# A change to a kernel

A Trainium2 kernel in raw Bass for eight cores. Each change is traced through the code before it is run; then its result is given, and at the end why.

## The inputs

From the reference program:

~~~python
D_MODEL = 1024
BATCH = 1
SEQ = 512
DEPTH = 1
GRID_W = 64
CTX_LEN = 256
N_HEADS = 8
QK_NOPE_DIM = 128
ROPE_DIM = 64
V_HEAD_DIM = 128
QK_HEAD_DIM = QK_NOPE_DIM + ROPE_DIM
Q_LORA_RANK = 256
KV_LORA_RANK = 128
ROPE_BASE = 10000.0
ATTN_SCALE = QK_HEAD_DIM ** -0.5
Q_BLOCK = 128
POOL_WINDOWS = (2, 4, 8, 16)
POOL_GROUPS = 4
POOL_WIDTH = D_MODEL
POOL_GROUP_DIM = POOL_WIDTH // POOL_GROUPS
N_BRANCHES = 2
KV_IN = KV_LORA_RANK + ROPE_DIM
Q_OFF = KV_IN
POOL_OFF = Q_OFF + Q_LORA_RANK
GATE_OFF = POOL_OFF + POOL_WIDTH
IN_WIDTH = GATE_OFF + N_BRANCHES * D_MODEL
PEER_HEADS = 8
N_KEYS = 128
N_EXPERTS = N_KEYS * N_KEYS
PEER_QDIM = 256
PEER_HALF = PEER_QDIM // 2
PEER_TOPK = 16
TOKEN_CHUNK = 128
EPS = 1e-6
kernel_name = "hybrid_mla_pool_peer_dit_block"
_drawn_inputs = setup_inputs
def setup_inputs(seed: int = 0) -> dict:
    key = jax.random.key(seed)
    ks = jax.random.split(key, 22)
    f32 = jnp.float32
    def nrm(k, shape, scale):
        return jax.random.normal(k, shape, f32) * scale
    def gain(k, shape):
        return 1.0 + 0.1 * jax.random.normal(k, shape, f32)
    return {
        "x": nrm(ks[0], (BATCH, SEQ, D_MODEL), 1.0),
        "c": nrm(ks[1], (BATCH, D_MODEL), 1.0),
        "ctx": nrm(ks[2], (BATCH, CTX_LEN, D_MODEL), 1.0),
        "c_ctx": nrm(ks[3], (D_MODEL,), 1.0),
        "w_ada": nrm(ks[4], (DEPTH, D_MODEL, 6 * D_MODEL), 0.5 * D_MODEL ** -0.5),
        "b_ada": nrm(ks[5], (DEPTH, 6 * D_MODEL), 0.01),
        "g_mix_pre": gain(ks[6], (DEPTH, D_MODEL)),
        "g_mix_post": gain(ks[7], (DEPTH, D_MODEL)),
        "g_ffn_pre": gain(ks[8], (DEPTH, D_MODEL)),
        "g_ffn_post": gain(ks[9], (DEPTH, D_MODEL)),
        "w_in": nrm(ks[10], (DEPTH, D_MODEL, IN_WIDTH), D_MODEL ** -0.5),
        "g_q_lora": gain(ks[11], (DEPTH, Q_LORA_RANK)),
        "w_uq": nrm(ks[12], (DEPTH, Q_LORA_RANK, N_HEADS * QK_HEAD_DIM), Q_LORA_RANK ** -0.5),
        "g_kv_lora": gain(ks[13], (DEPTH, KV_LORA_RANK)),
        "w_ukv": nrm(ks[14], (DEPTH, KV_LORA_RANK, N_HEADS * (QK_NOPE_DIM + V_HEAD_DIM)), KV_LORA_RANK ** -0.5),
        "w_pool": nrm(ks[15], (DEPTH, POOL_GROUPS, POOL_GROUP_DIM, POOL_GROUP_DIM), POOL_GROUP_DIM ** -0.5),
        "pool_scale": gain(ks[16], (DEPTH, POOL_WIDTH)),
        "w_out": nrm(ks[17], (DEPTH, D_MODEL, D_MODEL), D_MODEL ** -0.5),
        "peer_wq": nrm(ks[18], (DEPTH, D_MODEL, PEER_HEADS * PEER_QDIM), D_MODEL ** -0.5),
        "peer_keys": nrm(ks[19], (DEPTH, 2, N_KEYS, PEER_HALF), PEER_HALF ** -0.5),
        "peer_u": nrm(ks[20], (DEPTH, N_EXPERTS, D_MODEL), D_MODEL ** -0.5),
        "peer_v": nrm(ks[21], (DEPTH, N_EXPERTS, D_MODEL), D_MODEL ** -0.5),
    }
def setup_inputs(seed=0):
    import zlib
    import numpy as np
    out = dict(_drawn_inputs(seed))
    spreads = {}
    factors = {'g_q_lora': 3.154}
    for name, (base, spread) in spreads.items():
        noise = np.random.default_rng([zlib.crc32(name.encode()), seed]).standard_normal(out[name].shape)
        drawn = base * np.exp(spread * noise) if base else spread * noise
        out[name] = __import__('jax').numpy.asarray(drawn.astype(out[name].dtype))
    for name, factor in factors.items():
        out[name] = (out[name] * factor).astype(out[name].dtype)
    return out
~~~

## The kernel

This version passes the check below. Parts that the changes do not touch are left out, as marked.

~~~python
import concourse.bass as bass
from concourse import mybir
from contextlib import ExitStack
F32 = mybir.dt.float32
U32 = mybir.dt.uint32
ALU = mybir.AluOpType
ACT = mybir.ActivationFunctionType
AX = mybir.AxisListType
CORES = 8
P = 128
D = 1024
KC = D // P
T = 512
C = 256
KEYS = T + C
KT = KEYS // P
LT = T // P
OWN = T // CORES
PAD = 8
SPAN = OWN + 2 * PAD
MINE = slice(PAD, PAD + OWN)
H = 8
LAT = 128
ROPE = 64
KV_W = LAT + ROPE
QDIM = 192
SCALE = float(QDIM) ** -0.5
WINDOWS = (2, 4, 8, 16)
PH = 8
HG = PH // 2
NK = 128
TOPK = 16
SLOTS = HG * TOPK
EPS = 1e-6
CHUNK = 2 * D
QUARTER = P // 4
LOWEST = -3.0e38
COLS = {"b_ada": 48, "g_mix_pre": KC, "g_mix_post": KC, "g_ffn_pre": KC, "g_ffn_post": KC,
        "g_q": 2, "g_kv": 1, "eps": 1, "quarter": 2}
COL_AT = {}
# ... lines 41 to 44 left out
NCOLS = _n
TABLES = {"fold": 2 * OWN, "iota": TOPK, "rot_cos": LT * ROPE, "rot_sin": LT * ROPE, "rot_q": 2 * ROPE,
          "inv_count": len(WINDOWS) * OWN, "inside": SPAN}
TAB_AT = {}
# ... lines 49 to 52 left out
NTAB = _n
_ORDER = ("ada_mix*8 w_lora w_gate*2 uq*2 ada_rows uk w_gate*2 ada_rows w_gate*2 ada_rows w_gate*2 ada_rows "
          "ada_rows w_poolx*2 ada_rows w_poolx*2 ada_rows uv w_pool ada_rows w_out*2 ada_rows w_out*2 ada_rows*3 wq*8 "
          "ada_rows*4")
def _stream():
    seen, stream = {}, []
    for item in _ORDER.split():
        name, _, n = item.partition("*")
        for _ in range(int(n or 1)):
            stream.append((name, seen.get(name, 0), "dve" if name == "ada_rows" else "pe"))
            seen[name] = seen.get(name, 0) + 1
    return stream
STREAM = _stream()
AT = {(n, i): at for at, (n, i, _) in enumerate(STREAM)}
ROUTE_BEFORE = [0, 4, 16, 32]
AT_ONCE = SLOTS - 6
def _use_count(at):
    return sum(1 for _, _, e in STREAM[:at + 1] if e == STREAM[at][2])
class Steps:
    def __init__(self, eng, sem):
        self.eng, self.sem, self.n = eng, sem, 0
    def add(self, ins):
        ins.then_inc(self.sem, 1)
        self.n = self.n + 1
    def sync(self):
        self.eng.wait_ge(self.sem, self.n)
    def link(self, ins):
        self.add(ins)
        self.sync()
def build(nc, a, out):
    ctx = ExitStack()
    with ctx:
        arena_bytes = nc.sbuf_bytes_remaining // 64 * 64
        ctx.enter_context(nc.sbuf_tensor("arena", [P, arena_bytes // 4], F32))
        base = nc.sbuf_base - arena_bytes
        class Region:
            def __init__(self, at):
                self.at = at
            def __call__(self, name, shape, dt=F32):
                n = 4
                for s in shape[1:]:
                    n *= s
                n = (n + 31) // 32 * 32
                assert self.at + n <= arena_bytes, (name, self.at + n, arena_bytes)
                t = nc.alloc_sbuf_tensor_at(name, list(shape), dt, offset=base + self.at)
                self.at += n
                return t
        sb = Region(0)
# ... lines 101 to 111 left out
        modf_raw = sb("modf_raw", [P, 4 * KC])
        modf = sb("modf", [P, 4 * KC])
        gcol_mix = sb("gcol_mix", [P, KC])
        gcol_ffn = sb("gcol_ffn", [P, KC])
        a_ffn = sb("a_ffn", [P, KC])
        gq_scaled = sb("gq_scaled", [P, 2])
        spare = sb("spare", [P, 3])
        kv_ss = sb("kv_ss", [P, KT])
        kv_std = sb("kv_std", [P, KT])
        kv_rs = sb("kv_rs", [P, KT])
        nmax = sb("nmax", [P, 4])
        rsum = sb("rsum", [P, 4])
        rinv = sb("rinv", [P, 4])
        tok_std = sb("tok_std", [P, OWN])
        tok_rs = sb("tok_rs", [P, OWN])
        o_ss = sb("o_ss", [P, 1])
        o_std = sb("o_std", [P, 1])
        o_rs = sb("o_rs", [P, 1])
        x_own = sb("x_own", [P, KC, OWN])
        x_mid = sb("x_mid", [P, KC, OWN])
        hfd = sb("hfd", [P, KC, 2, OWN])
        hf_tok = sb("hf_tok", [P, D])
        idx = sb("idx", [P, SLOTS], U32)
        dot = sb("dot", [P, SLOTS])
        gel = sb("gel", [P, SLOTS])
        gate = sb("gate", [P, HG, TOPK])
        gsum = sb("gsum", [P, HG])
        grec = sb("grec", [P, HG])
        diag = [sb(f"diag{b}", [P, OWN]) for b in range(4)]
        EARLY = sb.at
        x_t = sb("x_t", [P, KC, KEYS])
        LATE_END = sb.at
        START = sb.at
        w_kv = sb("w_kv", [P, KC, KV_W])
        w_kva = sb("w_kva", [P, KC, 2, KV_W])
        START_END = sb.at
# ... lines 148 to 174 left out
        RING_AT = sb.at
        sb = Region(p_t_start)
        sq_x = [sb(f"sq_x{b}", [P, KEYS]) for b in range(2)]
        sb = Region(silu_bc_start)
# ... lines 179 to 185 left out
        sb = Region(START)
# ... lines 187 to 190 left out
        sb = Region(kv_start)
# ... lines 192 to 196 left out
        sb = Region(EARLY)
# ... lines 198 to 201 left out
        sb = Region(EARLY)
        y_tok = sb("y_tok", [P, D // 2])
        y_sq = sb("y_sq", [P, KC, OWN])
        xm_part = sb("xm_part", [P, OWN])
        y_n = sb("y_n", [P, KC, OWN])
        q_tok = [sb(f"q_tok{b}", [P, 2, P]) for b in range(2)]
        q_t = [sb(f"q_t{b}", [P, 2, P]) for b in range(2)]
        s_sb = [sb(f"s_sb{b}", [P, 2, NK]) for b in range(HG)]
        s_work = sb("s_work", [P, 2, NK])
        cand = sb("cand", [P, TOPK, TOPK])
        cand_work = sb("cand_work", [P, TOPK * TOPK])
        top = sb("top", [P, 2, TOPK])
        top_i = sb("top_i", [P, 2, TOPK], U32)
        best = sb("best", [P, TOPK])
        pos = sb("pos", [P, TOPK], U32)
        pos_half = sb("pos_half", [P, 2, TOPK], U32)
        pick = sb("pick", [P, 2, TOPK, TOPK])
        sel = sb("sel", [P, 2, TOPK])
        x_mid_tok = y_tok
        idx_last = [sb(f"idx_last{n}", [P, 1], U32) for n in range(2)]
        gcol_row = sb("gcol_row", [P, D // 2])
        gcol_diag = Region(START)("gcol_diag", [P, KC, P])
        assert sb.at <= LATE_END
        sb = Region(RING_AT)
        RING = (arena_bytes - RING_AT) // (4 * CHUNK)
        ring = [sb(f"ring{b}", [P, CHUNK]) for b in range(RING)]
        ps = ctx.enter_context(nc.psum_tensor("ps", [P, 8, 512], F32))
        def bank(n, w=512):
            return ps[:, n, 0:w]
        def banks2(n, w):
            return ps[:, n:n + 2, :].rearrange("p a b -> p (a b)")[:, 0:w]
        def tiles(n, w=OWN):
            return ps[:, n, 0:KC * w].rearrange("p (k t) -> p k t", t=w)
        def col(name, n=0):
            return cols[:, COL_AT[name] + n:COL_AT[name] + n + 1]
        def colv(name):
            return cols[:, COL_AT[name]:COL_AT[name] + COLS[name]]
        def table(name):
            return tab[:, TAB_AT[name]:TAB_AT[name] + TABLES[name]]
        def chunk(name, i, parts):
            w = a[name].shape[2]
            return ring[AT[name, i] % RING][:, 0:w].rearrange("p (a b) -> p a b", a=parts)
        def sem(name):
            return ctx.enter_context(nc.semaphore(name))
# ... lines 246 to 248 left out
        x_in = [sem(f"x_in{i}") for i in range(4)]
        ring_in = [sem(f"ring_in{b}") for b in range(RING)]
        rows_in = [sem(f"rows_in{b}") for b in range(RING)]
        pe_used, dve_used, v_used = sem("pe_used"), sem("dve_used"), sem("v_used")
        dve_step, act_step, pool_step = sem("dve_step"), sem("act_step"), sem("pool_step")
        ones_ready, silu_ready, silu_row_done = map(
# ... lines 255 to 274 left out
        h_pool_ready, pool_tok_ready, pool_turned, pooled_ready = map(
            sem, ("h_pool_ready", "pool_tok_ready", "pool_turned", "pooled_ready"))
        gates_ready, gp_ready, mrg_tok_ready, mrg_turned, mrg_ready = map(
            sem, ("gates_ready", "gp_ready", "mrg_tok_ready", "mrg_turned", "mrg_ready"))
        y_tok_ready, y_turned = sem("y_tok_ready"), sem("y_turned")
        y_sq_ready, y_sum_done, y_std_ready, x_mid_ready = map(
            sem, ("y_sq_ready", "y_sum_done", "y_std_ready", "x_mid_ready"))
        xm_part_ready = sem("xm_part_ready")
        xm_sq_ready, xm_sum_done, xm_std_ready = map(sem, ("xm_sq_ready", "xm_sum_done", "xm_std_ready"))
        hf_ready, hf_turned, hf_tok_ready = sem("hf_ready"), sem("hf_turned"), sem("hf_tok_ready")
        q_tok_ready, q_turned = sem("q_tok_ready"), sem("q_turned")
        gcol_ready, gdiag_ready, final_rows_done, final_rows_ready = map(
            sem, ("gcol_ready", "gdiag_ready", "final_rows_done", "final_rows_ready"))
        q_t_ready, sc_done, sc_copied = sem("q_t_ready"), sem("sc_done"), sem("sc_copied")
        logits_ready, gate_exp, idx_ready = sem("logits_ready"), sem("gate_exp"), sem("idx_ready")
        idx_last_ready, v_last_in = sem("idx_last_ready"), sem("v_last_in")
        dot_ready, gelu_ready, diag_ready = sem("dot_ready"), sem("gelu_ready"), sem("diag_ready")
        o_sq_ready, o_sum_done, o_std_ready, out_ready, out_stored = map(
            sem, ("o_sq_ready", "o_sum_done", "o_std_ready", "out_ready", "out_stored"))
        NCH = len(STREAM)
        def wait_free(eng, at):
            before = at - RING
            if before < 0:
                return
            if before >= NCH:
                eng.wait_ge(v_used, before - NCH + 1)
            else:
                eng.wait_ge(pe_used if STREAM[before][2] == "pe" else dve_used, _use_count(before))
        def wait_chunk(eng, name, i):
            at = AT[name, i]
            eng.wait_ge(ring_in[at % RING], 16 * (at // RING + 1))
        def wait_used(eng, name, i):
            eng.wait_ge(pe_used, _use_count(AT[name, i]))
        block = ctx.enter_context(nc.Block())
        @block.sync
        def _(sp):
            sp.dma_start(cond[:, :, :], a["cond"]).then_inc(cond_in, 16)
            sp.dma_start(ident[:, :], a["ident"]).then_inc(ident_in, 16)
            for at, (name, i, _) in enumerate(STREAM):
                if at < 4:
                    sp.dma_start(x_t[:, 2 * at:2 * at + 2, :], a["x_t"][:, 2 * at:2 * at + 2, :]).then_inc(x_in[at], 16)
                if at == 1:
                    sp.dma_start(w_kv[:, :, :], a["w_kv"]).then_inc(kv_w_in, 16)
                wait_free(sp, at)
                w = a[name].shape[2]
                sp.dma_start(ring[at % RING][:, 0:w], a[name][i]).then_inc(ring_in[at % RING], 16)
            for n in range(2):
                w = slice(n * D // 4, (n + 1) * D // 4)
                sp.wait_ge(out_ready, n + 1)
                sp.dma_start(out[:, w], x_mid_tok[:, w]).then_inc(out_stored, 16)
            sp.wait_ge(out_stored, 32)
        @block.gpsimd
        def _(pool):
            step = Steps(pool, pool_step)
            g = nc.gpsimd
            g.memset(ones[:, :], 1.0).then_inc(ones_ready, 1)
            g.memset(silu[:, :, :], 0.0).then_inc(silu_cleared, 1)
            for i in range(4):
                pool.wait_ge(x_in[i], 16)
            step.link(g.tensor_copy(x_own[:, :, :], x_t[:, :, MINE]))
            pool.wait_ge(table_in, 16)
            pool.wait_ge(h_ready, KC)
            pool.wait_ge(kv_done, 1)
            inside = table("inside").unsqueeze(1).to_broadcast([P, KC, SPAN])
            inv = table("inv_count").rearrange("p (g t) -> p g t", t=OWN)
            step.link(g.tensor_tensor(h_in[:, :, :], h_own[:, :, :], inside, ALU.mult))
            step.link(g.tensor_tensor(win[0][:, :, 1:SPAN], h_in[:, :, 0:SPAN - 1], h_in[:, :, 1:SPAN], ALU.add))
            lo, hi, sh, cur = 1, SPAN, 1, 0
            for n in range(len(WINDOWS)):
                step.link(g.tensor_tensor(h_pool[:, n, :, :], win[cur][:, :, MINE],
                                          inv[:, n, :].unsqueeze(1).to_broadcast([P, KC, OWN]), ALU.mult))
                g.tensor_tensor(h_pool[:, n, :, :], h_pool[:, n, :, :], h_in[:, :, MINE],
                                ALU.subtract).then_inc(h_pool_ready, 1)
                if n < len(WINDOWS) - 1:
                    nl, nh = lo + sh, hi - sh
                    step.link(g.tensor_tensor(win[1 - cur][:, :, nl:nh], win[cur][:, :, nl - sh:nh - sh],
                                              win[cur][:, :, nl + sh:nh + sh], ALU.add))
                    lo, hi, sh, cur = nl, nh, 2 * sh, 1 - cur
            pool.wait_ge(gates_ready, 2)
            pool.wait_ge(scale_in, 16)
            g.tensor_tensor(gates[:, 1, :], gates[:, 1, :], scale_row[:, :], ALU.mult).then_inc(gp_ready, 1)
            for s in range(SLOTS):
                at = NCH + s
                if s == SLOTS // 2:
                    pool.wait_ge(gcol_ready, 1)
                    g.tensor_tensor(gcol_diag[:, :, :], ident[:, :].unsqueeze(1).to_broadcast([P, KC, P]),
                                    gcol_ffn[:, :].unsqueeze(2).to_broadcast([P, KC, P]), ALU.mult).then_inc(gdiag_ready, 1)
                if s % 8 == 0:
                    pool.wait_ge(idx_ready, s // 8 + 1)
                wait_free(pool, at)
                if s == SLOTS - 1:
                    break
                g.indirect_dma_start(out=ring[at % RING][:, :], out_offset=None, in_=a["experts"],
                                     in_offset=bass.IndirectOffsetOnAxis(ap=idx[:, s:s + 1], axis=0),
                                     ).then_inc(rows_in[s % RING], 16)
            halves = a["experts"].rearrange("e (t d) -> (e t) d", t=2)
            pool.wait_ge(idx_last_ready, 2)
            for n, rows_of in enumerate((rows_in[s % RING], v_last_in)):
                g.indirect_dma_start(out=ring[at % RING][:, n * D:(n + 1) * D], out_offset=None, in_=halves,
                                     in_offset=bass.IndirectOffsetOnAxis(ap=idx_last[n][:, :], axis=0),
                                     ).then_inc(rows_of, 16)
        @block.scalar
        def _(act):
            step = Steps(act, act_step)
            f = nc.scalar.activation
            act.dma_start(cols[:, :], a["cols"]).then_inc(cols_in, 16)
            act.wait_ge(ones_ready, 1)
            f(spare[:, 0:1], ones[:, 0:1], ACT.Silu)
            act.wait_ge(cond_in, 16)
            act.wait_ge(silu_cleared, 1)
            f(silu[:, :, 0:2], cond[:, :, :], ACT.Silu).then_inc(silu_ready, 1)
            f(spare[:, 1:2], ones[:, 0:1], ACT.Sqrt)
            def square(k):
                act.wait_ge(x_in[k // 2], 16)
                if k >= 2:
                    act.wait_ge(sq_used, k - 1)
                f(sq_x[k % 2][:, :], x_t[:, k, :], ACT.Square).then_inc(sq_ready, 1)
            def mod_copy(k):
                wait_used(act, "ada_mix", k)
                if k >= 2:
                    act.wait_ge(mod_done, k - 1)
                f(mod_row[k % 2][:, :], bank(5 + k % 2, 2 * P), ACT.Copy).then_inc(mod_rows_ready, 1)
            def modulate(k):
                act.wait_ge(xn_ready, 1)
                act.wait_ge(a_mix_ready, k + 1)
                f(h_own[:, k, :], h_own[:, k, :], ACT.Identity, scale=a_mix[:, k, 0:1],
                  bias=modc[:, k, 0, 0:1]).then_inc(h_ready, 1)
# ... lines 402 to 426 left out
            for at in (0, QUARTER):
                f(shift_kv[at:at + 1, 0:LAT], ps[at:at + 1, 2, 2 * KV_W:2 * KV_W + LAT], ACT.Copy).then_inc(shift_kv_ready, 1)
                f(shift_kv[at:at + 1, LAT:], ps[at:at + 1, 3, 2 * KV_W:2 * KV_W + ROPE], ACT.Copy).then_inc(shift_kv_ready, 1)
            wait_used(act, "w_lora", 0)
            f(cq_tok[:, :], bank(0, P), ACT.Copy).then_inc(cq_tok_ready, 1)
            act.wait_ge(cq_turned, 1)
            f(cq_sq[:, :, :], bank(1, 2 * OWN).rearrange("p (a t) -> p a t", t=OWN), ACT.Square).then_inc(cq_sq_ready, 1)
            for t in range(KT):
                act.wait_ge(kv_copied, t // 2 + 1)
# ... lines 436 to 446 left out
            def prob_exp(qt):
                act.wait_ge(max_ready, qt + 1)
                f(prob[qt][:, :], banks2(2 * (qt % 2), KEYS), ACT.Exp, bias=nmax[:, qt:qt + 1],
                  accum_out=rsum[:, qt:qt + 1]).then_inc(exp_ready, 1)
            def pt_copy(qt):
                act.wait_ge(pt_turned, qt + 1)
                f(p_t[:, :, qt * P:(qt + 1) * P], banks2(4, KEYS).rearrange("p (k q) -> p k q", q=P),
                  ACT.Copy).then_inc(pt_even, 1)
# ... lines 455 to 471 left out
            act.wait_ge(y_turned, 1)
            f(y_sq[:, :, :], tiles(5), ACT.Square).then_inc(y_sq_ready, 1)
            act.wait_ge(y_sum_done, 1)
            f(tok_std[:, :], bank(6, OWN), ACT.Sqrt, scale=1.0 / D, bias=col("eps")).then_inc(y_std_ready, 1)
            act.wait_ge(x_mid_ready, 1)
            f(y_sq[:, :, :], x_mid[:, :, :], ACT.Square).then_inc(xm_sq_ready, 1)
            act.wait_ge(xm_sum_done, 1)
            f(tok_std[:, :], bank(7, OWN), ACT.Sqrt, scale=1.0 / D, bias=col("eps")).then_inc(xm_std_ready, 1)
            def route_copies(hg):
                wait_used(act, "wq", 2 * hg + 1)
                f(q_tok[hg % 2][:, :, :], bank(2 + hg % 2, 2 * P).rearrange("p (a t) -> p a t", t=P),
                  ACT.Copy).then_inc(q_tok_ready, 1)
                act.wait_ge(q_turned, hg + 1)
                f(q_t[hg % 2][:, :, :], bank(4 + hg % 2, 2 * P).rearrange("p (a t) -> p a t", t=P),
                  ACT.Copy).then_inc(q_t_ready, 1)
                act.wait_ge(sc_done, hg + 1)
                f(s_sb[hg][:, :, :], bank(6 + hg % 2, 2 * NK).rearrange("p (a n) -> p a n", n=NK),
                  ACT.Copy).then_inc(sc_copied, 1)
            def gate_e(hg):
                act.wait_ge(logits_ready, hg + 1)
                f(gate[:, hg, :], gate[:, hg, :], ACT.Exp, accum_out=gsum[:, hg:hg + 1]).then_inc(gate_exp, 1)
            route_copies(0)
            act.wait_ge(hf_turned, 1)
            f(hf_tok[:, :], banks2(0, D), ACT.Copy).then_inc(hf_tok_ready, 1)
            route_copies(1)
            route_copies(2)
            route_copies(3)
            for s in range(SLOTS):
                if s in ROUTE_BEFORE:
                    gate_e(ROUTE_BEFORE.index(s))
                act.wait_ge(dot_ready, s + 1)
                f(gel[:, s:s + 1], dot[:, s:s + 1], ACT.Gelu).then_inc(gelu_ready, 1)
                if s == SLOTS - 8:
                    act.wait_ge(final_rows_done, 1)
                    f(x_mid_tok[:, :], bank(4), ACT.Copy).then_inc(final_rows_ready, 1)
                    f(gcol_row[:, :], bank(5), ACT.Copy).then_inc(final_rows_ready, 1)
            f(spare[:, 2:3], col("eps"), ACT.Sqrt)
            act.wait_ge(v_used, SLOTS)
            f(y_sq.rearrange("p k t -> p (k t)"), bank(2), ACT.Square, accum_out=o_ss[:, :]).then_inc(o_sq_ready, 1)
            act.wait_ge(o_sum_done, 1)
            f(o_std[:, :], bank(3, 1), ACT.Sqrt, scale=1.0 / D, bias=col("eps")).then_inc(o_std_ready, 1)
        @block.vector
        def _(dve):
            step = Steps(dve, dve_step)
            v = nc.vector
            bada = colv("b_ada")
            def per_token(t):
                return t.unsqueeze(1).to_broadcast([P, KC, OWN])
            def per_feature(t):
                return t.unsqueeze(2).to_broadcast([P, KC, OWN])
            dve.wait_ge(silu_ready, 1)
            v.tensor_copy(silu_bc[:, :, :], silu[:, :, 0:1].to_broadcast([P, KC, P])).then_inc(silu_spread, 1)
            dve.wait_ge(silu_row_done, 1)
            v.tensor_copy(silu_row[:, :], banks2(2, D)).then_inc(silu_row_ready, 1)
            dve.wait_ge(cols_in, 16)
            for k in range(KC):
                dve.wait_ge(mod_done, k + 1)
                both = bada[:, 0:2 * KC].rearrange("p (w k) -> p w k", w=2)[:, :, k:k + 1].to_broadcast([P, 2, 2])
                v.tensor_tensor(modc[:, k, :, :], ps[:, 7, 0:4].rearrange("p (w s) -> p w s", w=2),
                                both, ALU.add).then_inc(mod_copied, 1)
                dve.wait_ge(mod_copied, k + 1)
# ... lines 533 to 536 left out
                for s in range(2):
                    v.tensor_scalar(w_kva[:, k, s, :], w_kv[:, k, :], a_mix[:, k, s:s + 1], None,
                                    ALU.mult).then_inc(w_kva_ready, 1)
                if k == 4:
                    dve.wait_ge(x_std_ready, 1)
                    step.link(v.reciprocal(own_rs[:, :], x_std[:, 0:SPAN]))
                    dve.wait_ge(x_std_turned, 1)
                    step.add(v.reciprocal(x_rs[:, :], ps[:, 1, C:C + KT]))
                    v.tensor_tensor(h_own[:, :, :], x_t[:, :, 0:SPAN], own_rs[:, :].unsqueeze(1).to_broadcast([P, KC, SPAN]),
                                    ALU.mult).then_inc(xn_ready, 1)
            step.link(v.tensor_scalar(gq_scaled[:, :], colv("g_q"), SCALE, None, ALU.mult))
            def mod_rows(i):
                if i == 0:
                    dve.wait_ge(silu_row_ready, 1)
                wait_chunk(dve, "ada_rows", i)
                rows = chunk("ada_rows", i, 2)
                for n in range(2):
                    m = 2 * i + n
                    ins = v.scalar_tensor_tensor(out=rows[:, n, :], in0=rows[:, n, :], scalar=1.0, in1=silu_row[:, :],
                                                 op0=ALU.mult, op1=ALU.mult, accum_out=modf_raw[:, m:m + 1])
                    if n == 0:
# ... lines 558 to 560 left out
            def mod_vector(n):
                dve.wait_ge(dve_used, 4 * n + 4)
                step.sync()
                at = slice(n * KC, (n + 1) * KC)
                step.link(v.tensor_tensor(modf[:, at], modf_raw[:, at], bada[:, (2 + n) * KC:(3 + n) * KC], ALU.add))
                return modf[:, at]
# ... lines 567 to 575 left out
            def pairs(t):
                return t.rearrange("p t (a h f) -> p t a h f", a=2, h=2)
# ... lines 578 to 608 left out
            wait_used(dve, "uk", 0)
            v.tensor_scalar(q_lat[:, :], bank(0), col("g_kv"), None, ALU.mult).then_inc(q_lat_ready, 1)
            def row_max(qt):
                dve.wait_ge(s_done, qt // 2 + 1)
                v.tensor_reduce(nmax[:, qt:qt + 1], banks2(2 * (qt % 2), KEYS), AX.X, ALU.max,
                                negate=True).then_inc(max_ready, 1)
            def norm_rows(qt):
                dve.wait_ge(exp_ready, qt + 1)
                step.link(v.reciprocal(rinv[:, qt:qt + 1], rsum[:, qt:qt + 1]))
                v.tensor_scalar(prob[qt][:, :], prob[qt][:, :], rinv[:, qt:qt + 1], None, ALU.mult).then_inc(prob_ready, 1)
            def pt_copy(qt):
                dve.wait_ge(pt_turned, qt + 1)
                v.tensor_copy(p_t[:, :, qt * P:(qt + 1) * P],
                              banks2(4, KEYS).rearrange("p (k q) -> p k q", q=P)).then_inc(pt_odd, 1)
# ... lines 623 to 635 left out
            dve.wait_ge(o_lat_done, 1)
            v.tensor_scalar(o_lat[:, :], bank(0), col("g_kv"), None, ALU.mult).then_inc(o_lat_ready, 1)
            for i in range(4, 7):
                mod_rows(i)
# ... lines 640 to 656 left out
            dve.wait_ge(xm_sq_ready, 1)
            v.tensor_reduce(xm_part[:, :], y_sq.rearrange("p k t -> p t k"), AX.X, ALU.add).then_inc(xm_part_ready, 1)
            for i in range(10, 12):
                mod_rows(i)
# ... lines 661 to 718 left out
            def gate_norm(hg):
                dve.wait_ge(gate_exp, hg + 1)
                step.link(v.reciprocal(grec[:, hg:hg + 1], gsum[:, hg:hg + 1]))
                step.link(v.tensor_scalar(gate[:, hg, :], gate[:, hg, :], grec[:, hg:hg + 1], None, ALU.mult))
            def expert_dot(s):
                dve.wait_ge(rows_in[s % RING], 16 * (s // RING + 1))
                u = ring[(NCH + s) % RING][:, 0:D]
                v.scalar_tensor_tensor(out=u, in0=u, scalar=1.0, in1=hf_tok[:, :], op0=ALU.mult, op1=ALU.mult,
                                       accum_out=dot[:, s:s + 1]).then_inc(dot_ready, 1)
            def expert_weight(s):
                dve.wait_ge(gelu_ready, s + 1)
                if s >= 4:
                    dve.wait_ge(v_used, s - 3)
                v.tensor_scalar(diag[s % 4][:, :], table("fold")[:, 0:OWN], gel[:, s:s + 1], gate[:, s // TOPK, s % TOPK:s % TOPK + 1],
                                ALU.mult, ALU.mult).then_inc(diag_ready, 1)
            for s in range(SLOTS):
                if s in ROUTE_BEFORE:
                    hg = ROUTE_BEFORE.index(s)
                    route(hg)
                    if hg == 0:
                        for i in range(12, 16):
                            mod_rows(i)
                        gt_f = mod_vector(3)
                        v.tensor_tensor(gcol_ffn[:, :], gt_f, colv("g_ffn_post"), ALU.mult).then_inc(gcol_ready, 1)
                        dve.wait_ge(hf_tok_ready, 1)
                    gate_norm(hg)
                    if hg == HG - 1:
                        dve.wait_ge(idx_ready, 2 * HG)
                        for n in range(2):
                            v.tensor_scalar(idx_last[n][:, :], idx[:, SLOTS - 1:], 2.0, float(n), ALU.mult,
                                            ALU.add).then_inc(idx_last_ready, 1)
                expert_dot(s)
                if 0 < s <= AT_ONCE:
                    expert_weight(s - 1)
                if s >= AT_ONCE:
                    expert_weight(s)
            dve.wait_ge(final_rows_ready, 2)
            dve.wait_ge(o_sq_ready, 1)
            step.add(v.tensor_tensor(gcol_row[:, :], bank(2), gcol_row[:, :], ALU.mult))
            dve.wait_ge(o_std_ready, 1)
            step.link(v.reciprocal(o_rs[:, :], o_std[:, :]))
            for n in range(2):
                w = slice(n * D // 4, (n + 1) * D // 4)
                v.scalar_tensor_tensor(out=x_mid_tok[:, w], in0=gcol_row[:, w], scalar=o_rs[:, :], in1=x_mid_tok[:, w],
                                       op0=ALU.mult, op1=ALU.add).then_inc(out_ready, 1)
        @block.tensor
        def _(pe):
            mm = nc.tensor.matmul
            def products(dst, weights, moving, n=KC):
                for k in range(n):
                    ins = mm(dst, weights(k), moving(k), start=(k == 0), stop=(k == n - 1))
                return ins
            def token_sums(dst, sq):
                return products(dst, lambda k: ones[:, :], lambda k: sq[:, k, :])
            def square_sums(k):
                pe.wait_ge(sq_ready, k + 1)
                q = slice((k % 4) * QUARTER, (k % 4 + 1) * QUARTER)
                mm(ps[q, 0, :], ones[:, q], sq_x[k % 2][:, 0:T], start=(k < 4), stop=(k >= 4), tile_position=(0, q.start))
                mm(ps[q, 1, 0:C], ones[:, q], sq_x[k % 2][:, T:KEYS], start=(k < 4), stop=(k >= 4),
                   tile_position=(0, q.start)).then_inc(sq_used, 1)
            def square_totals():
                pe.wait_ge(x_part_ready, 1)
                mm(bank(0), ones[:, :], x_std[:, 0:T], start=True, stop=True)
                mm(bank(1, C), ones[:, :], x_std[:, T:KEYS], start=True, stop=True).then_inc(x_sum_done, 1)
            def turn_x_std():
                pe.wait_ge(x_std_ready, 1)
                for t in range(KT):
                    ins = mm(ps[:, 1, C + t:C + t + 1], x_std[0:1, t * P:(t + 1) * P], ones[0:1, 0:1], start=True, stop=True)
                ins.then_inc(x_std_turned, 1)
            def mix_mod(k):
                wait_chunk(pe, "ada_mix", k)
                if k >= 2:
                    pe.wait_ge(mod_rows_ready, k - 1)
                w = chunk("ada_mix", k, KC)
                for j in range(KC):
                    q = slice((j % 4) * QUARTER, (j % 4 + 1) * QUARTER)
                    ins = mm(ps[q, 5 + k % 2, 0:2 * P], silu[:, j, :], w[:, j, :], start=(j < 4), stop=(j >= 4),
                             tile_position=(0, q.start))
                ins.then_inc(pe_used, 1)
            def mix_mod_turn(k):
                pe.wait_ge(mod_rows_ready, k + 1)
                if k >= 1:
                    pe.wait_ge(mod_copied, k)
                for n in range(2):
                    ins = mm(ps[:, 7, 2 * n:2 * n + 2], mod_row[k % 2][:, n * P:(n + 1) * P], colv("quarter"),
                             start=True, stop=True)
                ins.then_inc(mod_done, 1)
            def kv_product(k):
                pe.wait_ge(w_kva_ready, 2 * k + 2)
                for t in range(KT):
                    mm(ps[:, 2 + t // 2, (t % 2) * KV_W:(t % 2 + 1) * KV_W], x_t[:, k, t * P:(t + 1) * P],
                       w_kva[:, k, int(t >= LT), :], start=(k == 0 and t % 2 == 0), stop=False, skip_group_check=True)
                for s, at in enumerate((0, QUARTER)):
                    for bank_n, w in ((2, slice(0, LAT)), (3, slice(LAT, KV_W))):
                        ins = mm(ps[at:at + 1, bank_n, 2 * KV_W:2 * KV_W + w.stop - w.start], modc[:, k, 0, s:s + 1],
                                 w_kv[:, k, w], start=False, stop=False, skip_group_check=True, tile_position=(0, at))
                return ins
            def kv_shift():
                pe.wait_ge(shift_kv_ready, 4)
                for t in range(KT):
                    at = 0 if t < LT else QUARTER
                    ins = mm(ps[:, 2 + t // 2, (t % 2) * KV_W:(t % 2 + 1) * KV_W], x_std[at:at + 1, t * P:(t + 1) * P],
                             shift_kv[at:at + 1, :], start=False, stop=True, skip_group_check=True, tile_position=(at, 0))
                return ins
# ... lines 823 to 848 left out
            def project(name, i, bank_n, at, tokens):
                wait_chunk(pe, name, i)
                w = chunk(name, i, KC)
                for k in range(KC):
                    for half in range(2):
                        ins = mm(ps[half * OWN:(half + 1) * OWN, bank_n, at:at + P], tokens(k), w[:, k, half * P:(half + 1) * P],
                                 start=(k == 0), stop=(k == KC - 1), tile_position=(0, half * OWN))
                ins.then_inc(pe_used, 1)
            def turn_tiles(dst, src, n):
                for i in range(n):
                    ins = nc.tensor.transpose(dst[:, i * P:(i + 1) * P], src[:, i * P:(i + 1) * P], ident[:, :])
                return ins
            def own(k):
                return h_own[:, k, MINE]
            def pool_tiles(i):
                pe.wait_ge(h_pool_ready, i + 1)
                project("w_poolx", i, 6, i * P, lambda k: h_pool[:, i, k, :])
            def gate_tiles(i):
                project("w_gate", i, 6 + i // 4, (i % 4) * P, own)
# ... lines 868 to 912 left out
                def parts(qt):
                    return [(bank(2 * (qt % 2) + b, ks.stop - ks.start), ks) for b, ks in ((0, slice(0, T)), (1, slice(T, KEYS)))]
# ... lines 915 to 923 left out
            def turn(qt):
                pe.wait_ge(prob_ready, qt + 1)
                if qt >= 1:
                    pe.wait_ge(pt_odd if qt % 2 == 0 else pt_even, (qt + 1) // 2)
                for t in range(KT):
                    ins = nc.tensor.transpose(banks2(4, KEYS)[:, t * P:(t + 1) * P], prob[qt][:, t * P:(t + 1) * P], ident[:, :])
                ins.then_inc(pt_turned, 1)
# ... lines 931 to 965 left out
            for g in range(len(WINDOWS)):
                for k in range(2):
                    for half in range(2):
                        ins = mm(ps[half * OWN:(half + 1) * OWN, 2, g * P:(g + 1) * P], pooled[:, 2 * g + k, :],
                                 w[:, 2 * g + k, half * P:(half + 1) * P], start=(k == 0), stop=(k == 1),
                                 tile_position=(0, half * OWN))
            ins.then_inc(pe_used, 1)
            pe.wait_ge(mrg_tok_ready, 1)
# ... lines 974 to 979 left out
            pe.wait_ge(y_sq_ready, 1)
            token_sums(bank(6, OWN), y_sq).then_inc(y_sum_done, 1)
            pe.wait_ge(xm_part_ready, 1)
            mm(bank(7, OWN), ones[:, :], xm_part[:, :], start=True, stop=True).then_inc(xm_sum_done, 1)
            pe.wait_ge(keys_in, 16)
            pe.wait_ge(hf_ready, 2)
            for hg in range(HG):
# ... lines 987 to 993 left out
                turn_tiles(bank(4 + hg % 2), q_tok[hg % 2].rearrange("p a c -> p (a c)"), 2).then_inc(q_turned, 1)
                pe.wait_ge(q_t_ready, hg + 1)
                if hg >= 2:
                    pe.wait_ge(sc_copied, hg - 1)
                for p in range(2):
                    ins = mm(ps[:, 6 + hg % 2, p * NK:(p + 1) * NK], q_t[hg % 2][:, p, :], keys[:, p, :],
                             start=True, stop=True)
                ins.then_inc(sc_done, 1)
                if hg == 0:
                    for k in range(KC):
                        ins = nc.tensor.transpose(banks2(0, D)[:, k * P:(k + 1) * P],
                                                  hfd[:, k, :, :].rearrange("p a t -> p (a t)"), ident[:, :])
                    ins.then_inc(hf_turned, 1)
            for s in range(SLOTS):
                pe.wait_ge(diag_ready, s + 1)
                if s == SLOTS - 1:
                    pe.wait_ge(v_last_in, 16)
                rows = ring[(NCH + s) % RING][:, D:2 * D]
                for half in range(2):
                    ins = mm(ps[half * OWN:(half + 1) * OWN, 2, :], diag[s % 4][:, :], rows[:, half * D // 2:(half + 1) * D // 2],
                             start=(s == 0), stop=(s == SLOTS - 1), tile_position=(0, half * OWN))
                ins.then_inc(v_used, 1)
                if s == SLOTS - 10:
                    pe.wait_ge(gdiag_ready, 1)
                    for k in range(KC):
                        half, at = k // 4, (k % 4) * P
                        mm(ps[half * OWN:(half + 1) * OWN, 4, at:at + P], x_mid[:, k, :], ident[:, :], start=True, stop=True,
                           tile_position=(0, half * OWN))
                        ins = mm(ps[half * OWN:(half + 1) * OWN, 5, at:at + P], ones[:, 0:OWN], gcol_diag[:, k, :],
                                 start=True, stop=True, tile_position=(0, half * OWN))
                    ins.then_inc(final_rows_done, 1)
            pe.wait_ge(o_sq_ready, 1)
            mm(bank(3, 1), table("fold"), o_ss[:, :], start=True, stop=True).then_inc(o_sum_done, 1)
def _order(core):
    import numpy as np
    lo, hi = core * OWN - PAD, (core + 1) * OWN + PAD
    span = [t % T for t in range(lo, hi)]
    rest = [t for t in range(T) if t not in set(span)]
    inside = np.array([0 <= t < T for t in range(lo, hi)], np.float32)
    return np.array(span + rest), inside
def _tables(core):
    import numpy as np
    f = np.float32
    order, inside = _order(core)
    grid_w, n_freq = 64, ROPE // 4
    inv_freq = (f(10000.0) ** (-np.arange(n_freq, dtype=f) / f(n_freq))).astype(f)
    place = np.stack([order // grid_w, order % grid_w], axis=1).astype(f)
    ang = place[:, :, None] * inv_freq
    cos, sin = np.cos(ang).astype(f), np.sin(ang).astype(f)
    cos = np.stack([cos, cos], axis=2).reshape(T, ROPE)
    sin = np.stack([-sin, sin], axis=2).reshape(T, ROPE)
    mine = core * OWN + np.arange(OWN)
    inv = np.stack([1.0 / (np.minimum(mine + w // 2, T) - np.maximum(mine - w // 2, 0)) for w in WINDOWS]).astype(f)
    p = np.arange(P)
    def row(t):
        return np.broadcast_to(t.reshape(1, -1), (P, t.size))
    tabs = {
        "fold": (p[:, None] % OWN == np.arange(2 * OWN)[None, :] % OWN).astype(f),
        "iota": row(np.arange(TOPK, dtype=f)),
        "rot_cos": cos.reshape(LT, P, ROPE).transpose(1, 0, 2).reshape(P, -1),
        "rot_sin": sin.reshape(LT, P, ROPE).transpose(1, 0, 2).reshape(P, -1),
        "rot_q": np.tile(np.concatenate([cos[MINE], sin[MINE]], axis=1), (2, 1)),
        "inv_count": row(inv),
        "inside": row(inside),
    }
    return np.ascontiguousarray(np.concatenate([tabs[n] for n in TABLES], axis=1).astype(f))
def _layout(x, c, ctx, c_ctx, w_ada, b_ada, g_mix_pre, g_mix_post, g_ffn_pre, g_ffn_post, w_in, g_q_lora, w_uq,
            g_kv_lora, w_ukv, w_pool, pool_scale, w_out, peer_wq, peer_keys, peer_u, peer_v):
    import numpy as np
    def chunks(w):
        n = w.shape[1] // 256
        return w.reshape(KC, P, n, 256).transpose(2, 1, 0, 3).reshape(n, P, KC * 256)
    def vec(t):
        return t.reshape(-1, P).T
    win = w_in[0]
    q_off, pool_off, gate_off = KV_W, KV_W + 256, KV_W + 256 + D
    uq = w_uq[0].reshape(2, P, 2, H // 2, QDIM)
    uq = np.concatenate([uq[..., :P].reshape(2, P, 2, -1), uq[..., P:].reshape(2, P, 2, -1)], axis=-1)
    ukv = w_ukv[0].reshape(LAT, H, 2 * P)
    cols = np.concatenate([vec(b_ada[0]), vec(g_mix_pre[0]), vec(g_mix_post[0]), vec(g_ffn_pre[0]), vec(g_ffn_post[0]),
# ... lines 1074 to 1099 left out
    for core in range(CORES):
# ... lines 1101 to 1104 left out
def kernel(**inputs):
# ... lines 1106 to 1113 left out
    for name, w in maps[0].items():
        aps[name[3:]] = nc.dram_tensor(name, w.shape, _mybir.dt.from_np(w.dtype), kind="ExternalInput").ap()
    out = nc.dram_tensor("out_0", (P, D // 2), _mybir.dt.float32, kind="ExternalOutput").ap()
# ... lines 1117 to 1119 left out
    return _np.concatenate(parts, axis=0).reshape(1, T, D)
~~~

## The check

Each version is built for the chip and then run in the instruction-level simulator with its race detector on. The run must end, and the outputs must be finite and agree with the reference within bounds. A version can fail by a data race, a semaphore race, a deadlock, NaN or inf, wrong values, a read of memory that it has not written, or a refusal by the build. The simulator fills memory that was never written with NaN and refuses most reads of bytes that still belong to an earlier tile.

## Change 1, to the kernel above

~~~diff
--- before.py
+++ after.py
@@ -66,6 +66,10 @@
 AT = {(n, i): at for at, (n, i, _) in enumerate(STREAM)}
 ROUTE_BEFORE = [0, 4, 16, 32]
 AT_ONCE = SLOTS - 6
+SPLIT = SLOTS - 4
+PIECES = 4
+PIECE = D // PIECES
+PIECE_ORDER = (0, 2, 1, 3)
 def _use_count(at):
     return sum(1 for _, _, e in STREAM[:at + 1] if e == STREAM[at][2])
 class Steps:
@@ -218,7 +222,8 @@
         pick = sb("pick", [P, 2, TOPK, TOPK])
         sel = sb("sel", [P, 2, TOPK])
         x_mid_tok = y_tok
-        idx_last = [sb(f"idx_last{n}", [P, 1], U32) for n in range(2)]
+        idx_half = [sb(f"idx_half{n}", [P, SLOTS - SPLIT], U32) for n in range(2)]
+        idx_piece = sb("idx_piece", [P, PIECES], U32)
         gcol_row = sb("gcol_row", [P, D // 2])
         gcol_diag = Region(START)("gcol_diag", [P, KC, P])
         assert sb.at <= LATE_END
@@ -287,7 +292,9 @@
             sem, ("gcol_ready", "gdiag_ready", "final_rows_done", "final_rows_ready"))
         q_t_ready, sc_done, sc_copied = sem("q_t_ready"), sem("sc_done"), sem("sc_copied")
         logits_ready, gate_exp, idx_ready = sem("logits_ready"), sem("gate_exp"), sem("idx_ready")
-        idx_last_ready, v_last_in = sem("idx_last_ready"), sem("v_last_in")
+        idx_half_ready, y_done = sem("idx_half_ready"), sem("y_done")
+        v_half_in = [sem(f"v_half_in{n}") for n in range(SLOTS - 1 - SPLIT)]
+        v_piece_in = [sem(f"v_piece_in{j}") for j in range(PIECES)]
         dot_ready, gelu_ready, diag_ready = sem("dot_ready"), sem("gelu_ready"), sem("diag_ready")
         o_sq_ready, o_sum_done, o_std_ready, out_ready, out_stored = map(
             sem, ("o_sq_ready", "o_sum_done", "o_std_ready", "out_ready", "out_stored"))
@@ -353,6 +360,7 @@
             pool.wait_ge(gates_ready, 2)
             pool.wait_ge(scale_in, 16)
             g.tensor_tensor(gates[:, 1, :], gates[:, 1, :], scale_row[:, :], ALU.mult).then_inc(gp_ready, 1)
+            halves = a["experts"].rearrange("e (t d) -> (e t) d", t=2)
             for s in range(SLOTS):
                 at = NCH + s
                 if s == SLOTS // 2:
@@ -362,17 +370,26 @@
                 if s % 8 == 0:
                     pool.wait_ge(idx_ready, s // 8 + 1)
                 wait_free(pool, at)
-                if s == SLOTS - 1:
-                    break
-                g.indirect_dma_start(out=ring[at % RING][:, :], out_offset=None, in_=a["experts"],
-                                     in_offset=bass.IndirectOffsetOnAxis(ap=idx[:, s:s + 1], axis=0),
-                                     ).then_inc(rows_in[s % RING], 16)
-            halves = a["experts"].rearrange("e (t d) -> (e t) d", t=2)
-            pool.wait_ge(idx_last_ready, 2)
-            for n, rows_of in enumerate((rows_in[s % RING], v_last_in)):
-                g.indirect_dma_start(out=ring[at % RING][:, n * D:(n + 1) * D], out_offset=None, in_=halves,
-                                     in_offset=bass.IndirectOffsetOnAxis(ap=idx_last[n][:, :], axis=0),
-                                     ).then_inc(rows_of, 16)
+                if s < SPLIT:
+                    g.indirect_dma_start(out=ring[at % RING][:, :], out_offset=None, in_=a["experts"],
+                                         in_offset=bass.IndirectOffsetOnAxis(ap=idx[:, s:s + 1], axis=0),
+                                         ).then_inc(rows_in[s % RING], 16)
+                else:
+                    if s == SPLIT:
+                        pool.wait_ge(idx_half_ready, 2)
+                    g.indirect_dma_start(out=ring[at % RING][:, 0:D], out_offset=None, in_=halves,
+                                         in_offset=bass.IndirectOffsetOnAxis(ap=idx_half[0][:, s - SPLIT:s - SPLIT + 1], axis=0),
+                                         ).then_inc(rows_in[s % RING], 16)
+            for s in range(SPLIT, SLOTS - 1):
+                g.indirect_dma_start(out=ring[(NCH + s) % RING][:, D:2 * D], out_offset=None, in_=halves,
+                                     in_offset=bass.IndirectOffsetOnAxis(ap=idx_half[1][:, s - SPLIT:s - SPLIT + 1], axis=0),
+                                     ).then_inc(v_half_in[s - SPLIT], 16)
+            pieces = a["experts"].rearrange("e (t d) -> (e t) d", d=PIECE)
+            pool.wait_ge(idx_half_ready, 2 + PIECES)
+            for j in PIECE_ORDER:
+                g.indirect_dma_start(out=ring[(NCH + SLOTS - 1) % RING][:, D + j * PIECE:D + (j + 1) * PIECE], out_offset=None,
+                                     in_=pieces, in_offset=bass.IndirectOffsetOnAxis(ap=idx_piece[:, j:j + 1], axis=0),
+                                     ).then_inc(v_piece_in[j], 16)
         @block.scalar
         def _(act):
             step = Steps(act, act_step)
@@ -506,7 +523,7 @@
                     f(x_mid_tok[:, :], bank(4), ACT.Copy).then_inc(final_rows_ready, 1)
                     f(gcol_row[:, :], bank(5), ACT.Copy).then_inc(final_rows_ready, 1)
             f(spare[:, 2:3], col("eps"), ACT.Sqrt)
-            act.wait_ge(v_used, SLOTS)
+            act.wait_ge(y_done, 1)
             f(y_sq.rearrange("p k t -> p (k t)"), bank(2), ACT.Square, accum_out=o_ss[:, :]).then_inc(o_sq_ready, 1)
             act.wait_ge(o_sum_done, 1)
             f(o_std[:, :], bank(3, 1), ACT.Sqrt, scale=1.0 / D, bias=col("eps")).then_inc(o_std_ready, 1)
@@ -745,8 +762,11 @@
                     if hg == HG - 1:
                         dve.wait_ge(idx_ready, 2 * HG)
                         for n in range(2):
-                            v.tensor_scalar(idx_last[n][:, :], idx[:, SLOTS - 1:], 2.0, float(n), ALU.mult,
-                                            ALU.add).then_inc(idx_last_ready, 1)
+                            v.tensor_scalar(idx_half[n][:, :], idx[:, SPLIT:], 2.0, float(n), ALU.mult,
+                                            ALU.add).then_inc(idx_half_ready, 1)
+                        for j in range(PIECES):
+                            v.tensor_scalar(idx_piece[:, j:j + 1], idx[:, SLOTS - 1:], 2.0 * PIECES, float(PIECES + j), ALU.mult,
+                                            ALU.add).then_inc(idx_half_ready, 1)
                 expert_dot(s)
                 if 0 < s <= AT_ONCE:
                     expert_weight(s - 1)
@@ -1006,12 +1026,20 @@
                     ins.then_inc(hf_turned, 1)
             for s in range(SLOTS):
                 pe.wait_ge(diag_ready, s + 1)
+                rows = ring[(NCH + s) % RING][:, D:2 * D]
                 if s == SLOTS - 1:
-                    pe.wait_ge(v_last_in, 16)
-                rows = ring[(NCH + s) % RING][:, D:2 * D]
+                    for j in PIECE_ORDER:
+                        pe.wait_ge(v_piece_in[j], 16)
+                        half, at = j // 2, j % 2 * PIECE
+                        ins = mm(ps[half * OWN:(half + 1) * OWN, 2, at:at + PIECE], diag[s % 4][:, :],
+                                 rows[:, j * PIECE:(j + 1) * PIECE], start=False, stop=(j % 2 == 1), tile_position=(0, half * OWN))
+                    ins.then_inc(y_done, 1)
+                    break
+                if s >= SPLIT:
+                    pe.wait_ge(v_half_in[s - SPLIT], 16)
                 for half in range(2):
                     ins = mm(ps[half * OWN:(half + 1) * OWN, 2, :], diag[s % 4][:, :], rows[:, half * D // 2:(half + 1) * D // 2],
-                             start=(s == 0), stop=(s == SLOTS - 1), tile_position=(0, half * OWN))
+                             start=(s == 0), stop=False, tile_position=(0, half * OWN))
                 ins.then_inc(v_used, 1)
                 if s == SLOTS - 10:
                     pe.wait_ge(gdiag_ready, 1)
~~~

### Trace

1. The hunks, in order.
 - Constants: SPLIT = 60, PIECES = 4, PIECE = 256, PIECE_ORDER = (0, 2, 1, 3).
 - SBUF: `idx_last` (two [P,1]) becomes `idx_half` (two [P,4]) and `idx_piece` [P,4], all U32. `gcol_row` behind them moves.
 - Semaphores: two go. `idx_half_ready`, `y_done`, three `v_half_in` and four `v_piece_in` come.
 - Pool: full rows for s < 60, u halves for s = 60..63, then v halves for 60..62, then four v pieces for 63.
 - Scalar: `wait_ge(y_done, 1)` replaces `wait_ge(v_used, SLOTS)`.
 - Vector: two index writes of width 4 and four of width 1.
 - Tensor: bank 2 is finished by four 256-column matmuls, and `v_used` is no longer raised for s = 63.

2. Space under `assert sb.at <= LATE_END`. From EARLY: y_tok 2048, y_sq 2048, xm_part 256 and y_n 2048 give 6400. q_tok and q_t bring 10496, s_sb 14592, s_work, cand and cand_work 17664. top, top_i, best, pos and pos_half bring 18176, pick 20224, sel 20352. The new index tiles take 32 bytes each, giving 20448, and gcol_row brings 22496. The span is x_t, 8*768*4 = 24576. It fits.

3. Does moving names by 32 bytes expose an old tenant? `idx_piece` lies at 20416..20448, where `gcol_row` began, and the end of `gcol_row` covers 32 more bytes of old x_t, k = 7. The DVE writes idx_piece at s = 32, after dots built on the whole attention and routing chain. ACT writes gcol_row after `final_rows_done`. The printed readers of x_t are the squares, `kv_product`, the Pool copy of MINE and `h_own`, and all feed that chain. The other EARLY tenants (lines 198 to 201) are left out. No printed access conflicts.

4. Index values. An experts row is 2048 wide, u then v. In `halves`, row 2e is u and 2e+1 is v, and `tensor_scalar(..., 2.0, float(n))` gives exactly these. In `pieces`, d = 256 makes 8 rows per expert, and v piece j is 8e + 4 + j. The code has `2.0 * PIECES` = 8 and `float(PIECES + j)`. The largest is 8*16383 + 7 = 131071, inside the row count 131072 and below 2^24, so fp32 arithmetic is exact. `idx[:, SPLIT:]` is [P,4], matching idx_half. Column s - 60 runs 0..3 for u and 0..2 for v.

5. Are the idx columns 60..62 ready when the DVE reads them? The DVE does `wait_ge(idx_ready, 2 * HG)` = 8. Pool's own gate at s = 56 is 56//8+1 = 8, which covers columns 56..63. The writer is inside `route`, left out, but 8 is the gate that already covers all 64 columns for Pool.

6. `idx_half_ready`: increments 1 and 2 are idx_half[0] and [1], 3..6 the pieces, all from the DVE. The Trainium skill's page on PSUM says the VectorE queue is strict FIFO. Pool waits for 2 at s = 60, before reading either half tile, and 2+4 = 6 before the pieces. Every increment belongs to one engine, so no other producer can meet the wait.

7. Ring data. For s = 59: a full row, `rows_in[59 % RING]` +16, and the DVE waits for `16 * (s // RING + 1)`. For s = 60..63 the u half gives the same +16 on the same semaphore, so the counts are unchanged. PE for s < 60 gets the v half through rows_in, dot_ready, gelu_ready and diag_ready. For s = 60, 61, 62 it waits for `v_half_in[0..2]` at 16, and for s = 63 for each `v_piece_in[j]` at 16. Each late DMA has its own semaphore, so partial counts of two DMAs cannot mix, a hazard the Trainium skill's DMA page describes.

8. Reuse of the slots. The v half of slot 60 is issued later than its u half, but `wait_free(pool, at)` for 60 came before both, asking v_used >= 61-RING. That covers the old matmul's read of D:2D and, through diag_ready, the DVE's in-place dot in 0:D. For 63 the wait is v_used >= 64-RING, before the pieces. The new dots write only 0:D and the late DMAs write only D:2D, so those are disjoint.

9. Can Pool hang? At s = 63 it waits for v_used >= 64-RING while no v half of 60..62 has been issued. PE can reach v_used = 60 without them, so RING must be at least 4. RING <= 3 would need more than about 176 KiB below the ring. The tiles up to START_END that print total about 60 KiB, with x_t 24 KiB and w_kv/w_kva 18 KiB the largest. Lines 148 to 174 are left out, so RING cannot be formed exactly. No printed line makes it that small.

10. The other end of the chain: `expert_weight(63)` waits for v_used >= 60, met by PE s = 59. `expert_weight(62)` waits for 59. Dots 60..63 need only u halves. After the loop Pool issues v 60, 61, 62, then the pieces, with no wait on v_used. PE raises v_used to 63 and stops. The removed `wait_ge(v_used, SLOTS)` was the only printed wait for 64, and the largest wait_free asks 64-RING. Nothing is left waiting.

11. PE arithmetic at s = 63. j = 0: half 0, at 0, rows 0:256. j = 2: half 1, at 0, rows 512:768. j = 1: half 0, at 256, rows 256:512. j = 3: half 1, at 256, rows 768:1024. This matches `rows[:, half * D // 2:...]` of the earlier slots. diag[3] is [P,64], the output is 64 partitions by 256 fp32 in one bank, and column tiles 0 and 64 match the output starts. The flag is start=False, so every column adds to bits set at s = 0.

12. Could the start between the halves clear anything? At s = 0, half 0 clears quadrants 0 and 1 and half 1 clears quadrants 2 and 3. The s = 54 matmuls go to banks 4 and 5. Bank 2 is undisturbed.

13. The stop flags: `stop=(j % 2 == 1)`. Columns 0:256 of each half never see stop=True, while their bank × quadrants are closed by the later piece, j = 1 or 3. The Trainium skill's PSUM page says last_mm has no observable effect on hardware. There is a group check, as `skip_group_check` in `kv_product` shows. If it keys on the zero region, each half stays open until its last piece and closes once. If it keys on the exact output range it might object. Nothing printed shows the latter.

14. The end read. `y_done` rides on the j = 3 matmul. The TensorE page says matmuls complete in program order, so all four pieces have landed when ACT squares bank 2. The DVE reads bank 2 only after `o_sq_ready`, so the two readers do not collide. PE then waits for o_sq_ready and writes bank 3.

15. Added semaphores: net seven. The printed names leave room.

16. Weighing. No race, lost wait or wrong index was found. The riskiest new access is PE's piecewise read of slot 63, closed by `pe.wait_ge(v_piece_in[j], 16)` before each matmul and by the earlier `wait_free(pool, at)`. The remaining doubts are the group check on split ranges, the 131072-row source view, and RING being at least 4. The forecast is that the version passes.

Verdict before the run: it passes the check (chance of passing: 84 in 100).

### Result

The version passed the check. It also gave the right result on a Trainium2 chip.

## Why change 1 passed

A near version failed with a data race:

~~~text
PsumBankConflict: PSUM bank conflict (core 0): Activation READ(ps) and the earlier PE WRITE(ps) both use PSUM bank 2, partitions 0-31, and nothing orders them: the earlier instruction is PE instruction #895 and engine Activation is only synchronized with PE instructions through #894.
Prior Instruction I-2834 :  PE Matmult wait:S[v_piece_in1]>=16 out=[dt.float32@ps_set+1280:[[4096, 64], [1, 256]]] in=[dt.float32@ring7_172_set+1280:[[2048, 128], [1, 256]], dt.float32@diag3_91_set:[[64, 128], [1, 64]]] start_tensor_calc=False stop_tensor_calc=True tile_size=(128, 64) tile_position=(0, 0) 
[cut]
~~~

From that version to this one (the hunks that bear on the fault; 2 others are left out):

~~~diff
--- before.py
+++ after.py
@@ -293,5 +293,5 @@
         q_t_ready, sc_done, sc_copied = sem("q_t_ready"), sem("sc_done"), sem("sc_copied")
         logits_ready, gate_exp, idx_ready = sem("logits_ready"), sem("gate_exp"), sem("idx_ready")
-        idx_half_ready, y_cols_done = sem("idx_half_ready"), sem("y_cols_done")
+        idx_half_ready, y_done = sem("idx_half_ready"), sem("y_done")
         v_half_in = [sem(f"v_half_in{n}") for n in range(SLOTS - 1 - SPLIT)]
         v_piece_in = [sem(f"v_piece_in{j}") for j in range(PIECES)]
@@ -524,9 +524,6 @@
                     f(gcol_row[:, :], bank(5), ACT.Copy).then_inc(final_rows_ready, 1)
             f(spare[:, 2:3], col("eps"), ACT.Sqrt)
-            for n in range(2):
-                act.wait_ge(y_cols_done, n + 1)
-                w = slice(n * PIECE, (n + 1) * PIECE)
-                f(y_sq.rearrange("p k t -> p (k t)")[:, w], ps[:, 2, w], ACT.Square,
-                  accum_out=o_ss[:, n:n + 1]).then_inc(o_sq_ready, 1)
+            act.wait_ge(y_done, 1)
+            f(y_sq.rearrange("p k t -> p (k t)"), bank(2), ACT.Square, accum_out=o_ss[:, :]).then_inc(o_sq_ready, 1)
             act.wait_ge(o_sum_done, 1)
             f(o_std[:, :], bank(3, 1), ACT.Sqrt, scale=1.0 / D, bias=col("eps")).then_inc(o_std_ready, 1)
@@ -777,8 +774,6 @@
                     expert_weight(s)
             dve.wait_ge(final_rows_ready, 2)
-            for n in range(2):
-                dve.wait_ge(y_cols_done, n + 1)
-                w = slice(n * PIECE, (n + 1) * PIECE)
-                step.add(v.tensor_tensor(gcol_row[:, w], ps[:, 2, w], gcol_row[:, w], ALU.mult))
+            dve.wait_ge(o_sq_ready, 1)
+            step.add(v.tensor_tensor(gcol_row[:, :], bank(2), gcol_row[:, :], ALU.mult))
             dve.wait_ge(o_std_ready, 1)
             step.link(v.reciprocal(o_rs[:, :], o_std[:, :]))
@@ -1038,7 +1033,6 @@
                         half, at = j // 2, j % 2 * PIECE
                         ins = mm(ps[half * OWN:(half + 1) * OWN, 2, at:at + PIECE], diag[s % 4][:, :],
-                                 rows[:, j * PIECE:(j + 1) * PIECE], start=False, stop=True, tile_position=(0, half * OWN))
-                        if half == 1:
-                            ins.then_inc(y_cols_done, 1)
+                                 rows[:, j * PIECE:(j + 1) * PIECE], start=False, stop=(j % 2 == 1), tile_position=(0, half * OWN))
+                    ins.then_inc(y_done, 1)
                     break
                 if s >= SPLIT:
~~~

The easiest break is the hand-over of bank 2. The four piece matmuls run in `PIECE_ORDER = (0, 2, 1, 3)` and all write bank 2. `ins.then_inc(y_done, 1)` stands after the loop, so it rides on piece 3, and ACT squares `bank(2)` only after `act.wait_ge(y_done, 1)`. Matmuls complete in program order (the Trainium skill's TensorE page), so all four pieces have landed by then. The DVE reads the bank only after `dve.wait_ge(o_sq_ready, 1)`, hence after ACT.

The near version raised `y_cols_done` under `if half == 1`, so first on piece 2. ACT then read `ps[:, 2, 0:256]` while piece 1 could still write. The message names that pair: PE #895 waits on `v_piece_in1` and writes `ps_set+1280` = 2*512 + 256, that is bank 2, columns 256:512, and ACT is synchronized only through #894, in this order piece 2. The columns are disjoint but the bank is the same. The message and the skill's PSUM page both give the deciding rule: conflicts go by bank and partitions (32-partition quadrants), not by address.

The near version's DVE also read bank 2 behind only `y_cols_done`, unordered with ACT. The printed part of the message does not show that pair, and the passing code's `o_sq_ready` wait removes it.

The trace in hindsight. The forecast was right, and step 14 decided it: `y_done` on piece 3, then ACT, then the DVE. The recount agrees: 22496 of 24576 bytes, largest piece row 131071, net seven semaphores, `v_used` ending at 63. Step 16 ranked the `v_piece_in` reads as riskiest, whereas the near run broke at the hand-over that step 14 closed.

The pass settles step 13's doubt about the stop flags and step 16's about the source view. `ring7` in the near message implies RING of at least 8, which answers step 9. Steps 3, 5 and 9 rested partly on left-out lines.

To carry over. When a matmul output is cut into column pieces so that readers can start early, check that every PE write to that bank and its quadrants, not only to the columns read, is ordered before or after the ACT or DVE read, and that the two readers are ordered with each other.
